# PEER expert value sum in the first token block: split between TensorE and VectorE

A Trainium2 kernel in raw Bass, reviewed for correctness before it was run.

## The reference

~~~python
import jax, jax.numpy as jnp
from jax import lax
import numpy as np
D_MODEL = 1024
BATCH = 1
SEQ = 512
DEPTH = 1
RMS_EPS = 1e-6
HG_HEADS = 4
HG_DK = 128
HG_DV = 128
HG_WIDTH = 512
HG_CHUNK = 64
RW_HEADS = 8
RW_HEAD = 64
RW_WIDTH = 512
RW_DECAY_LORA = 64
RW_AAA_LORA = 64
RW_GATE_LORA = 128
RW_GN_EPS = 64e-5
RW_COLS = 1792
IN_WIDTHS = (512, 512, 512, 512, 1792, 1024, 1024)
IN_COLS = 5888
PK_HEADS = 8
PK_DIM = 128
PK_HALF = 64
N_KEYS = 128
N_EXPERTS = 16384
PK_TOPK = 16
PEER_BLOCK = 128
PLE_DIM = 256
kernel_name = "hgrn2_rwkv7_peer_hybrid_block"
def rms_norm(x, w):
    xf = x.astype(jnp.float32)
    y = xf * lax.rsqrt(jnp.mean(xf * xf, axis=-1, keepdims=True) + RMS_EPS)
    return (y * w.astype(jnp.float32)).astype(x.dtype)
def split_cols(cols, widths):
    out, start = [], 0
    for wd in widths:
        out.append(cols[..., start:start + wd])
        start += wd
    return out
def hgrn2_mixer(q, f_logit, i_val, g_out, lb, norm_w):
    B, S, _ = q.shape
    nc = S // HG_CHUNK
    f32 = jnp.float32
    q = jax.nn.silu(q.astype(f32)) * (HG_DK ** -0.5)
    f = lb + (1.0 - lb) * jax.nn.sigmoid(f_logit.astype(f32))
    log_f = jnp.log(f)
    k = 1.0 - f
    v = i_val.astype(f32)
    def to_chunks(t, d):
        return t.reshape(B, nc, HG_CHUNK, HG_HEADS, d).transpose(1, 0, 3, 2, 4)
    qc = to_chunks(q, HG_DK)
    kc = to_chunks(k, HG_DK)
    gc = to_chunks(log_f, HG_DK)
    vc = to_chunks(v, HG_DV)
    causal = jnp.tril(jnp.ones((HG_CHUNK, HG_CHUNK), dtype=bool))[:, :, None]
    def step(state, inp):
        q_c, k_c, v_c, g_c = inp
        b = jnp.cumsum(g_c, axis=2)
        o_inter = jnp.einsum('bhtk,bhkv->bhtv', q_c * jnp.exp(b), state)
        diff = b[:, :, :, None, :] - b[:, :, None, :, :]
        dec = jnp.where(causal, jnp.exp(jnp.where(causal, diff, 0.0)), 0.0)
        att = jnp.einsum('bhtk,bhsk,bhtsk->bhts', q_c, k_c, dec)
        o_intra = jnp.einsum('bhts,bhsv->bhtv', att, v_c)
        b_last = b[:, :, -1:, :]
        new_state = jnp.exp(b_last[:, :, 0, :])[..., None] * state + jnp.einsum('bhsk,bhsv->bhkv', k_c * jnp.exp(b_last - b), v_c)
        return new_state, o_inter + o_intra
    s0 = jnp.zeros((B, HG_HEADS, HG_DK, HG_DV), f32)
    _, o = lax.scan(step, s0, (qc, kc, vc, gc))
    o = o.transpose(1, 0, 3, 2, 4).reshape(B, S, HG_HEADS, HG_DV)
    o = o * lax.rsqrt(jnp.mean(o * o, axis=-1, keepdims=True) + RMS_EPS)
    o = o.reshape(B, S, HG_WIDTH) * norm_w.astype(f32) * jax.nn.silu(g_out.astype(f32))
    return o.astype(g_out.dtype)
def rwkv7_mixer(rw, mu, w0, w2, a0, a2, g2, k_k, k_a, r_k, ln_w, ln_b):
    B, S, _ = rw.shape
    f32 = jnp.float32
    prev = jnp.pad(rw, ((0, 0), (1, 0), (0, 0)))[:, :S]
    rw = rw + (prev - rw) * mu
    r, k, v, wd, ad, gd = split_cols(rw, (RW_WIDTH, RW_WIDTH, RW_WIDTH, RW_DECAY_LORA, RW_AAA_LORA, RW_GATE_LORA))
    w_log = -jax.nn.softplus(-(w0 + jnp.tanh(wd) @ w2).astype(f32)) - 0.5
    decay = jnp.exp(-jnp.exp(w_log))
    a = jax.nn.sigmoid((a0 + ad @ a2).astype(f32))
    g = (jax.nn.sigmoid(gd) @ g2).astype(f32)
    def heads(t):
        return t.astype(f32).reshape(B, S, RW_HEADS, RW_HEAD)
    r = heads(r)
    k = heads(k)
    v = heads(v)
    decay = heads(decay)
    a = heads(a)
    kk = k * k_k.astype(f32).reshape(RW_HEADS, RW_HEAD)
    kk = kk / jnp.maximum(jnp.sqrt(jnp.sum(kk * kk, axis=-1, keepdims=True)), 1e-12)
    k = k * (1.0 + (a - 1.0) * k_a.astype(f32).reshape(RW_HEADS, RW_HEAD))
    def step(state, inp):
        r_t, w_t, k_t, v_t, kk_t, a_t = inp
        sa = jnp.einsum('bhvk,bhk->bhv', state, kk_t)
        state = state * w_t[:, :, None, :] - sa[..., None] * (kk_t * a_t)[:, :, None, :] + v_t[..., None] * k_t[:, :, None, :]
        return state, jnp.einsum('bhvk,bhk->bhv', state, r_t)
    xs = (jnp.moveaxis(r, 1, 0), jnp.moveaxis(decay, 1, 0), jnp.moveaxis(k, 1, 0), jnp.moveaxis(v, 1, 0), jnp.moveaxis(kk, 1, 0), jnp.moveaxis(a, 1, 0))
    s0 = jnp.zeros((B, RW_HEADS, RW_HEAD, RW_HEAD), f32)
    _, y = lax.scan(step, s0, xs)
    y = jnp.moveaxis(y, 0, 1)
    mean = jnp.mean(y, axis=-1, keepdims=True)
    var = jnp.mean(jnp.square(y - mean), axis=-1, keepdims=True)
    y = ((y - mean) * lax.rsqrt(var + RW_GN_EPS)).reshape(B, S, RW_WIDTH) * ln_w.astype(f32) + ln_b.astype(f32)
    bonus = jnp.sum(r * k * r_k.astype(f32).reshape(RW_HEADS, RW_HEAD), axis=-1, keepdims=True) * v
    y = (y + bonus.reshape(B, S, RW_WIDTH)) * g
    return y.astype(rw.dtype)
def peer_ffn(h, wq, sub_keys, u_emb, v_emb):
    B, S, D = h.shape
    f32 = jnp.float32
    h_blocks = h.reshape(B * S // PEER_BLOCK, PEER_BLOCK, D)
    def block(hb):
        tb = hb.shape[0]
        q = (hb @ wq).reshape(tb, PK_HEADS, 2, PK_HALF)
        sc = jnp.einsum('thcd,cnd->thcn', q, sub_keys).astype(f32)
        s_top, i_top = lax.top_k(sc, PK_TOPK)
        cand = s_top[:, :, 0, :, None] + s_top[:, :, 1, None, :]
        c_s, c_i = lax.top_k(cand.reshape(tb, PK_HEADS, PK_TOPK * PK_TOPK), PK_TOPK)
        idx1 = jnp.take_along_axis(i_top[:, :, 0], c_i // PK_TOPK, axis=-1)
        idx2 = jnp.take_along_axis(i_top[:, :, 1], c_i % PK_TOPK, axis=-1)
        idx = idx1 * N_KEYS + idx2
        gate = jax.nn.softmax(c_s, axis=-1)
        u = jnp.take(u_emb, idx, axis=0)
        act = jax.nn.gelu(jnp.einsum('td,thkd->thk', hb, u).astype(f32), approximate=False)
        v_sel = jnp.take(v_emb, idx, axis=0)
        return jnp.einsum('thk,thkd->td', (gate * act).astype(hb.dtype), v_sel)
    return lax.map(block, h_blocks).reshape(B, S, D)
def setup_inputs(seed: int = 0) -> dict:
    key = jax.random.key(seed)
    ks = jax.random.split(key, 32)
    f32 = jnp.float32
    def nrm(k, shape, scale):
        return jax.random.normal(k, shape, f32) * scale
    def gain(k, shape):
        return 1.0 + 0.02 * jax.random.normal(k, shape, f32)
    return {
        "x": nrm(ks[0], (BATCH, SEQ, D_MODEL), 1.0),
        "p": nrm(ks[1], (DEPTH, BATCH, SEQ, PLE_DIM), 1.0),
        "norm_mix_w": gain(ks[2], (DEPTH, D_MODEL)),
        "w_in": nrm(ks[3], (DEPTH, D_MODEL, IN_COLS), D_MODEL ** -0.5),
        "hg_lb": nrm(ks[4], (DEPTH + 1, HG_WIDTH), 0.1),
        "hg_norm_w": gain(ks[5], (DEPTH, HG_WIDTH)),
        "rw_mu": jax.random.uniform(ks[6], (DEPTH, RW_COLS), f32),
        "rw_w0": jax.random.uniform(ks[7], (DEPTH, RW_WIDTH), f32, minval=-5.5, maxval=-0.5),
        "rw_w2": nrm(ks[8], (DEPTH, RW_DECAY_LORA, RW_WIDTH), 0.1),
        "rw_a0": nrm(ks[9], (DEPTH, RW_WIDTH), 0.1),
        "rw_a2": nrm(ks[10], (DEPTH, RW_AAA_LORA, RW_WIDTH), 0.1),
        "rw_g2": nrm(ks[11], (DEPTH, RW_GATE_LORA, RW_WIDTH), RW_GATE_LORA ** -0.5),
        "rw_k_k": 0.85 + nrm(ks[12], (DEPTH, RW_WIDTH), 0.02),
        "rw_k_a": gain(ks[13], (DEPTH, RW_WIDTH)),
        "rw_r_k": nrm(ks[14], (DEPTH, RW_WIDTH), 0.1),
        "rw_ln_w": gain(ks[15], (DEPTH, RW_WIDTH)),
        "rw_ln_b": nrm(ks[16], (DEPTH, RW_WIDTH), 0.02),
        "w_branch_hg": nrm(ks[17], (DEPTH, HG_WIDTH, D_MODEL), HG_WIDTH ** -0.5),
        "w_branch_rw": nrm(ks[18], (DEPTH, RW_WIDTH, D_MODEL), RW_WIDTH ** -0.5),
        "w_out": nrm(ks[19], (DEPTH, D_MODEL, D_MODEL), D_MODEL ** -0.5),
        "norm_ffn_w": gain(ks[20], (DEPTH, D_MODEL)),
        "peer_wq": nrm(ks[21], (DEPTH, D_MODEL, PK_HEADS * PK_DIM), D_MODEL ** -0.5),
        "peer_keys": nrm(ks[22], (DEPTH, 2, N_KEYS, PK_HALF), PK_HALF ** -0.5),
        "peer_u": nrm(ks[23], (DEPTH, N_EXPERTS, D_MODEL), D_MODEL ** -0.5),
        "peer_v": nrm(ks[24], (DEPTH, N_EXPERTS, D_MODEL), PK_HEADS ** -0.5),
        "norm_ple_w": gain(ks[25], (DEPTH, D_MODEL)),
        "ple_proj": nrm(ks[26], (DEPTH, PLE_DIM, D_MODEL), PLE_DIM ** -0.5),
        "ple_gate": nrm(ks[27], (DEPTH, D_MODEL, D_MODEL), D_MODEL ** -0.5),
        "final_norm_w": gain(ks[28], (D_MODEL,)),
    }
def reference(x, p, norm_mix_w, w_in, hg_lb, hg_norm_w, rw_mu, rw_w0, rw_w2, rw_a0, rw_a2, rw_g2, rw_k_k, rw_k_a, rw_r_k, rw_ln_w, rw_ln_b, w_branch_hg, w_branch_rw, w_out, norm_ffn_w, peer_wq, peer_keys, peer_u, peer_v, norm_ple_w, ple_proj, ple_gate, final_norm_w):
    lower_bounds = jnp.cumsum(jax.nn.softmax(hg_lb.astype(jnp.float32), axis=0), axis=0)
    for i in range(DEPTH):
        h = rms_norm(x, norm_mix_w[i])
        cols = h @ w_in[i]
        hq, hf, hi, hgo, rw_cols, gate_hg, gate_rw = split_cols(cols, IN_WIDTHS)
        y_hg = hgrn2_mixer(hq, hf, hi, hgo, lower_bounds[i], hg_norm_w[i])
        y_rw = rwkv7_mixer(rw_cols, rw_mu[i], rw_w0[i], rw_w2[i], rw_a0[i], rw_a2[i], rw_g2[i], rw_k_k[i], rw_k_a[i], rw_r_k[i], rw_ln_w[i], rw_ln_b[i])
        merged = jax.nn.sigmoid(gate_hg) * (y_hg @ w_branch_hg[i]) + jax.nn.sigmoid(gate_rw) * (y_rw @ w_branch_rw[i])
        x = x + merged @ w_out[i]
        x = x + peer_ffn(rms_norm(x, norm_ffn_w[i]), peer_wq[i], peer_keys[i], peer_u[i], peer_v[i])
        ple_g = jax.nn.sigmoid(rms_norm(x, norm_ple_w[i]) @ ple_gate[i])
        x = x + ple_g * (p[i] @ ple_proj[i])
    return rms_norm(x, final_norm_w)
_drawn_inputs = setup_inputs
def setup_inputs(seed=0):
    import zlib
    import numpy as np
    out = dict(_drawn_inputs(seed))
    spreads = {}
    factors = {'hg_lb': 5.641,
     'hg_norm_w': 43.839,
     'rw_w2': 2.951,
     'rw_a0': 2.946,
     'rw_k_k': 126.347,
     'rw_k_a': 4.35,
     'rw_ln_w': 50.81,
     'rw_ln_b': 54.07,
     'norm_ple_w': 200.0,
     'final_norm_w': 20.478,
     'norm_ffn_w': 16.422}
    for name, (base, spread) in spreads.items():
        noise = np.random.default_rng([zlib.crc32(name.encode()), seed]).standard_normal(out[name].shape)
        drawn = base * np.exp(spread * noise) if base else spread * noise
        out[name] = __import__('jax').numpy.asarray(drawn.astype(out[name].dtype))
    for name, factor in factors.items():
        out[name] = (out[name] * factor).astype(out[name].dtype)
    return out
~~~

## The kernel before

This version passed the check below.

Parts that the change does not touch are left out, as marked.

~~~python
from contextlib import ExitStack
import concourse.bass as bass
from concourse import mybir
F32 = mybir.dt.float32
I32 = mybir.dt.int32
U32 = mybir.dt.uint32
ALU = mybir.AluOpType
ACT = mybir.ActivationFunctionType
AX = mybir.AxisListType
P = 128
SEQ = 512
D = 1024
KD = D // P
NB = SEQ // P
EPS = 1e-6
GN_EPS = 64e-5
HG_HEADS = 4
RW_HEADS = 8
PAIRS = RW_HEADS // 2
RH = 64
LEVELS = [64, 32, 16, 8, 4, 2, 1]
STRIP = 256
RING = 3
PK_HEADS = 8
N_KEYS = 128
TOPK = 16
PLE = 256
CAND = [TOPK // (i + 1) for i in range(TOPK)]
N_CAND = sum(CAND)
EXP_HALF = 0.6065306597126334
LOWEST = -3.0e38
N_CONSTANTS = 9 + 6 * len(LEVELS)
SLOT = 512
X2_AT = [3, 0, 1, 2]
COLS = {}
_at = 0
for _name, _n in [("norm_mix", 8), ("mu", 14), ("w0", 4), ("a0", 4), ("k_k", 4), ("k_a", 4), ("r_k", 4),
                  ("ln_w", 4), ("ln_b", 4), ("lb0", 4), ("lb1", 4), ("hg_norm", 4), ("norm_ple", 8)]:
    COLS[_name] = (_at, _n)
    _at += _n
N_COLS = _at
RW_STRIPS = [14, 10, 11, 8, 9, 12, 13]
FEATURE_STRIPS = RW_STRIPS + [0, 1, 2, 3, 6, 7]
TOKEN_STRIPS = [4, 5]
GATE_STRIPS = list(range(15, 23))
class Link:
    def __init__(self, eng, sem):
        self.eng, self.sem, self.n = eng, sem, 0
    def __call__(self, ins):
        ins.then_inc(self.sem, 1)
        self.n += 1
        self.eng.wait_ge(self.sem, self.n)
    def restart(self):
        self.eng.sem_clear(self.sem)
        self.n = 0
class Core:
    def __init__(self, nc, ctx):
        self.nc, self.phase_sems = nc, []
        self.const = ctx.enter_context(nc.sbuf_tensor("const", [P, 3072], F32))
        self.arena = ctx.enter_context(nc.sbuf_tensor("arena", [P, 97 * SLOT], F32))
        self.bank = [ctx.enter_context(nc.psum_tensor(f"bank{i}", [P, 512], F32)) for i in range(8)]
        at = 0
        def const(n):
            nonlocal at
            at += n
            return self.const[:, at - n:at]
        self.ident = const(P)
        self.ones_pair = const(P)
        self.ones_full = const(P)
        self.mask_t = const(len(LEVELS) * P).rearrange("p (l t) -> p l t", t=P)
        self.mask_n = const(len(LEVELS) * P).rearrange("p (l t) -> p l t", t=P)
        self.causal = const(2 * P).rearrange("p (a t) -> p a t", a=2)
        self.masks = self.const[:, 0:at]
# ... lines 74 to 80 left out
    def sem(self, name):
        self.phase_sems.append(self.nc.alloc_semaphore(name=name))
        return self.phase_sems[-1]
    def end_phase(self):
        self.nc.clear_and_free_semaphores(self.phase_sems)
        self.phase_sems = []
        self.nc.all_engine_barrier()
    def col(self, name, i):
        at, _ = COLS[name]
        return self.cols[:, at + i:at + i + 1]
    def slots(self, at, n, inner=SLOT):
        return self.arena[:, at * SLOT:(at + n) * SLOT].rearrange("p (a b) -> p a b", b=inner)
def mixer_inputs(core):
    return {
        "h_t": core.slots(0, 8), "r": core.slots(8, 4), "k": core.slots(12, 4), "v": core.slots(16, 4),
        "ld": core.slots(20, 4), "hq": core.slots(24, 4), "hgo": core.slots(28, 4), "sgd": core.slots(32, 1)[:, 0, :],
# ... lines 97 to 129 left out
def project(core, x, w_in_strips, params, w2, a2, g2):
# ... lines 131 to 180 left out
    a_link = core.sem("project_scalar_link")
    n_rw = 2 * len(RW_STRIPS)
    n_feature = 2 * len(FEATURE_STRIPS)
    rw_tiles = [(low, 12), (gd, 13)]
    for name, first in (("k", 4), ("r", 0), ("v", 8)):
        rw_tiles += [(m[name][:, j, :], first + j) for j in range(4)]
    with nc.Block() as block:
# ... lines 188 to 202 left out
        def _(pe):
# ... lines 204 to 206 left out
            for dk in range(KD):
                for b in range(NB):
                    if dk >= 2 and b == 0:
                        pe.wait_ge(h_ready, dk - 1)
                    ins = pe.transpose(bank[6 + dk % 2][:, b * P:(b + 1) * P], xs[:, b, dk * P:(dk + 1) * P], core.ident)
                ins.then_inc(turned, 1)
            pe.wait_ge(h_ready, KD)
            def strips(i, count):
                for s in range(count):
                    pe.wait_ge(strip_loaded[s], 16 * (i + 1))
                    for half in range(2):
                        tile = 2 * s + half
                        if not (isinstance(i, int) and i == 0):
                            pe.wait_ge(cols_taken, 6 * i + tile - 5)
                        for k in range(KD):
# ... lines 222 to 237 left out
            for j in range(PAIRS):
# ... lines 239 to 241 left out
                pe.matmul(bank[6 + j % 2][:], core.ones_pair, sq[:, j, :], start=True, stop=True).then_inc(norm_done, 1)
            with pe.Fori(2, len(FEATURE_STRIPS) // RING) as i:
                strips(i, RING)
            strips(len(FEATURE_STRIPS) // RING, 1)
            t = n_feature
            for n in range(len(FEATURE_STRIPS), len(FEATURE_STRIPS) + len(TOKEN_STRIPS)):
                pe.wait_ge(strip_loaded[n % RING], 16 * (n // RING + 1))
                for b in range(NB):
# ... lines 250 to 256 left out
        def _(act):
# ... lines 258 to 305 left out
            for j in range(12):
# ... lines 307 to 312 left out
                ins = act.activation(sig[:, j % 2, :], bank[t % 6][:], ACT.Sigmoid)
                if not 4 <= j < 8:
                    dest = m["hq"][:, j, :] if j < 4 else m["hgo"][:, j - 8, :]
                    ins = act.activation(dest, bank[t % 6][:], ACT.Copy)
# ... lines 317 to 325 left out
        def _(v):
# ... lines 327 to 347 left out
            top = core.stats[:, 32:36]
            link(v.tensor_tensor(top, lb0, lb1, ALU.max))
            v.tensor_tensor(lb_t[:, 0, :], lb0, top, ALU.subtract)
            v.tensor_tensor(lb_t[:, 1, :], lb1, top, ALU.subtract).then_inc(lb_diff, 1)
# ... lines 352 to 414 left out
def mix(core):
# ... lines 416 to 461 left out
    with nc.Block() as block:
# ... lines 463 to 468 left out
        def _(act):
            act.wait_ge(first_state, 1)
            act.nop().then_inc(act_end, 1)
            with act.Fori(0, NB) as c:
                act.wait_ge(pe_end, c + 1)
# ... lines 474 to 523 left out
        def _(v):
            link = Link(v, vector_link)
            v.wait_ge(first_state, 1)
            v.nop().then_inc(dve_end, 1)
            with v.Fori(0, NB) as c:
                v.wait_ge(pe_end, c + 1)
# ... lines 530 to 615 left out
        def _(pe):
            pe.wait_ge(first_state, 1)
            pe.nop().then_inc(pe_end, 1)
            with pe.Fori(0, NB) as c:
                pe.wait_ge(act_end, c + 1)
# ... lines 621 to 698 left out
                ins.then_inc(s["rhs_ready"], 1)
                pe.wait_ge(s["hg_att"], after("hg_att", c, len(LEVELS) + 1))
                for h in range(HG_HEADS):
                    to = bank[0][:, h * P:(h + 1) * P]
# ... lines 703 to 733 left out
                ins.then_inc(s["state_ready"], 1)
                pe.nop().then_inc(pe_end, 1)
def finish(core, x, w_in_strips, g2, w_branch_hg, w_branch_rw, w_out, norm_ffn, wq):
    nc = core.nc
# ... lines 738 to 747 left out
    w_out_sb = core.slots(57, 16, D)
    x2 = core.slots(41, 8, D)[:, X2_AT[0], :]
    wq_sb = core.slots(0, 16, D)
    h_tok, h_t, q_t = core.slots(33, 2, D)[:, 0, :], core.slots(28, 2, P), core.slots(49, 8)[:, :, 0:P]
# ... lines 752 to 787 left out
    with nc.Block() as block:
        @block.sync
        def _(sp):
# ... lines 791 to 803 left out
            sp.wait_ge(gates_ready, 16)
            sp.dma_start(x2, x[0:P, :]).then_inc(x_loaded, 16)
            sp.dma_start(w_out_sb, w_out.rearrange("(k p) n -> p k n", p=P)).then_inc(w_out_loaded, 16)
            sp.dma_start(wq_sb, wq.rearrange("(k p) n -> p k n", p=P)).then_inc(wq_loaded, 16)
        @block.tensor
        def _(pe):
# ... lines 810 to 859 left out
            for h in range(PK_HEADS):
# ... lines 861 to 864 left out
                for k in range(KD):
                    if h == 0 and k % 4 == 0:
                        pe.wait_ge(turned_taken, 1 + k // 4)
                    ins = pe.matmul(bank[h % 2][:, 0:P], wq_sb[:, k, h * P:(h + 1) * P], h_t[:, k, :], start=(k == 0),
# ... lines 869 to 871 left out
        def _(act):
            act.wait_ge(g2_loaded, 16)
            act.nop().then_inc(gates_taken, 4)
            with act.Fori(0, PAIRS) as j:
                one = bass.ds(j, 1)
# ... lines 877 to 892 left out
            act.wait_ge(x2_ready, 2)
            act.activation(junk, x2, ACT.Square, accum_out=ssq).then_inc(squares, 1)
            act.wait_ge(ms_ready, 1)
            act.activation(root, mean, ACT.Sqrt).then_inc(x2_rooted, 1)
# ... lines 897 to 904 left out
        def _(v):
            link = Link(v, v_link)
            v.nop().then_inc(y_done, 1)
            with v.Fori(0, PAIRS) as j:
                one = bass.ds(j, 1)
                def col(name):
                    return core.cols[:, bass.ds(j + COLS[name][0], 1)]
                y, o = m["ld"][:, one, :], m["hq"][:, one, :]
                link(v.scalar_tensor_tensor(out=rk, in0=m["r"][:, one, :], scalar=col("r_k"), in1=m["k"][:, one, :],
# ... lines 914 to 945 left out
            for half in range(2):
                v.wait_ge(out_ready, half + 1)
                part = x2[:, half * 512:(half + 1) * 512]
                v.tensor_tensor(part, part, bank[4 + half][:], ALU.add).then_inc(x2_ready, 1)
            v.wait_ge(squares, 1)
# ... lines 951 to 953 left out
            v.wait_ge(weights, 144)
            v.scalar_tensor_tensor(out=h_tok, in0=x2, scalar=rstd, in1=norm_row, op0=ALU.mult,
                                   op1=ALU.mult).then_inc(h_ready, 1)
def experts(core, x, w_out, wq, keys_t, u_emb, v_emb, ple_gate, ple_proj, p_in, final_norm, out):
# ... lines 958 to 960 left out
    turns = NB * PK_HEADS // 2
    per_block = PK_HEADS // 2
    picks = 2 * TOPK
    depth = 8
    diags = 4
    uses = picks // depth
    x2, h_tok, q_t = core.slots(41, 8, D), core.slots(33, 8, D), core.slots(49, 8)
    u_ring, v_ring = core.slots(0, 16, D), core.slots(57, 16, D)
    keys = core.slots(16, 1, 2 * N_KEYS)[:, 0, :]
    sc = core.slots(17, 1, N_KEYS)
    rest = core.slots(18, 1, N_KEYS)
    q_now = core.slots(19, 1, P)[:, 0:2, :]
    diag = core.slots(31, 1, P)
    onehot = core.arena[:, 91 * SLOT:91 * SLOT + picks * N_CAND]
    others = slice(P, SEQ)
    piece = [core.slots(75 + 4 * i, 4, STRIP) for i in range(4)]
# ... lines 977 to 992 left out
    def small(*shape, dt=F32):
# ... lines 994 to 999 left out
        if dt != F32:
            ap = ap.bitcast(dt)
        return ap if len(shape) == 1 else ap.rearrange("p (a b) -> p a b", b=shape[1])
    top, top_i, top_f = small(4, TOPK), small(4, TOPK, dt=U32), small(4, TOPK)
    cand, cand_id, cand_rest = small(2, N_CAND), small(2, N_CAND), small(2, N_CAND)
    best, best_i, best_f = small(2, TOPK), small(2, TOPK, dt=U32), small(2, TOPK)
    ids_f, shifted, weight = small(picks), small(2, TOPK), small(2, TOPK)
    total, inverse = small(2), small(2)
    gate_next, gate_now = small(2, TOPK), small(2, TOPK)
    ids = small(2, picks, dt=U32)
    dots, gelu, coef = small(2, TOPK), small(2, TOPK), small(2, TOPK)
    assert at <= 31 * SLOT
    keys_zero = core.sem("keys_zeroed")
    keys_loaded = core.sem("keys_loaded")
    ple_loaded = core.sem("ple_weights_loaded")
    u_loaded = [core.sem(f"u_row_loaded{i}") for i in range(depth)]
    v_loaded = [core.sem(f"v_row_loaded{i}") for i in range(depth)]
    u_used = core.sem("u_row_used")
    v_used = core.sem("v_row_used")
    q_staged = core.sem("query_staged")
    sc_ready = core.sem("key_scores_ready")
    sc_taken = core.sem("key_scores_taken")
    ids_ready = core.sem("ids_ready")
    shift_ready = core.sem("best_scores_shifted")
    exp_ready = core.sem("best_scores_exp")
    gelu_ready = core.sem("gelu_ready")
    coef_ready = core.sem("coefficients_ready")
    diag_ready = core.sem("diagonal_ready")
    acc_taken = core.sem("sum_taken")
    v_link = core.sem("experts_vector_link")
    carrier = core.sem("experts_gpsimd_wait_carrier")
    carrier_v = core.sem("experts_vector_wait_carrier")
    carrier_a = core.sem("experts_scalar_wait_carrier")
    branch_ready = core.sem("others_branch_ready")
    branch_used = core.sem("others_branch_used")
    merged_ready = core.sem("others_merged_ready")
    w_out_loaded = [core.sem(f"others_w_out_loaded{i}") for i in range(4)]
    wq_loaded = [core.sem(f"others_wq_loaded{i}") for i in range(4)]
    x_loaded = core.sem("others_x_loaded")
    out_ready = core.sem("others_w_out_summed")
    x2_ready = core.sem("others_x2_ready")
    squares = core.sem("others_squares_summed")
    ms_ready = core.sem("others_mean_squares_ready")
    rooted = core.sem("others_rooted")
    h_ready = core.sem("others_input_ready")
    turned = core.sem("others_input_turned")
    turned_taken = core.sem("others_input_turned_taken")
    q_ready = core.sem("others_queries_ready")
    q_taken = core.sem("others_queries_taken")
    end_free = core.sem("end_buffers_free")
    end_staged = core.sem("end_inputs_staged")
    end_squared = core.sem("end_squares_summed")
    end_ms = core.sem("end_mean_square_ready")
    end_rooted = core.sem("end_rooted")
    end_rstd_ready = core.sem("end_rstd_ready")
    end_turned = core.sem("end_inputs_turned")
    end_turned_taken = core.sem("end_inputs_turned_taken")
    end_gate = core.sem("end_gate_summed")
    end_proj = core.sem("end_proj_summed")
    end_gated = core.sem("end_gated")
    end_x = core.sem("end_x_ready")
    end_y = core.sem("end_output_ready")
    stored = core.sem("end_output_stored")
    def out_parts(q):
        return {2: range(0, 5), 3: range(5, 10), 4: range(10, 12)}.get(q, ())
    def query_heads(q):
        return {5: (0, 1), 6: (2, 3, 4), 7: (5, 6, 7)}.get(q, ())
    with nc.Block() as block:
        @block.sync
        def _(sp):
            sp.wait_ge(keys_zero, 1)
            for c in range(2):
                sp.dma_start(keys[RH * c:RH * (c + 1), c * N_KEYS:(c + 1) * N_KEYS], keys_t[c]).then_inc(keys_loaded, 16)
            for i in range(4):
                sp.wait_ge(branch_ready, 4 * (i + 1))
                sp.dma_start(piece[i], w_out.rearrange("(k p) n -> p k n", p=P)[:, :, i * STRIP:(i + 1) * STRIP],
                             ).then_inc(w_out_loaded[i], 16)
            sp.wait_ge(merged_ready, KD)
            sp.dma_start(x_others, x[P:, :].rearrange("(b p) d -> p b d", p=P)).then_inc(x_loaded, 16)
            for i in range(4):
                sp.wait_ge(out_ready, 3 * (i + 1))
                sp.dma_start(piece[i], wq.rearrange("(k p) n -> p k n", p=P)[:, :, i * STRIP:(i + 1) * STRIP],
                             ).then_inc(wq_loaded[i], 16)
            sp.wait_ge(q_ready, PK_HEADS)
            sp.dma_start(ple_gate_sb, ple_gate.rearrange("(k p) n -> p k n", p=P)).then_inc(ple_loaded, 16)
            sp.dma_start(ple_proj_sb, ple_proj.rearrange("(k p) n -> p k n", p=P)).then_inc(ple_loaded, 16)
            sp.dma_start(p_sb, p_in.rearrange("(b p) d -> p b d", p=P)).then_inc(ple_loaded, 16)
            sp.dma_start(final_row, final_norm.partition_broadcast(P)).then_inc(ple_loaded, 16)
            for b in range(NB):
                sp.wait_ge(end_y, b + 1)
                sp.dma_start(out[b * P:(b + 1) * P, :], y_all[:, b, :]).then_inc(stored, 16)
            sp.wait_ge(stored, 16 * NB)
        @block.gpsimd
        def _(gp):
            gp.memset(keys, 0.0).then_inc(keys_zero, 1)
            def gather(n, parity, half):
                for table, ring, loaded, used in ((u_emb, u_ring, u_loaded, u_used), (v_emb, v_ring, v_loaded, v_used)):
                    for k in range(half * TOPK, (half + 1) * TOPK):
                        gp.wait_ge(used, picks * n + k + 1)
                        gp.sem_inc(carrier, 1)
                        gp.indirect_dma_start(ring[:, k % depth, :], None, table,
                                              bass.IndirectOffsetOnAxis(ap=ids[:, parity, k:k + 1], axis=0),
                                              ).then_inc(loaded[k % depth], 16)
            with gp.Fori(0, turns, 2) as n:
                for parity in range(2):
# ... lines 1105 to 1109 left out
        def _(pe):
            pe.nop().then_inc(v_used, depth)
            pe.wait_ge(keys_loaded, 32)
            def key_scores(n):
# ... lines 1114 to 1166 left out
                    output(i)
                if q == 5:
                    for i in range(6):
                        turn_input(i)
                for h in query_heads(q):
                    queries(h)
            def end_inputs(b):
                pe.wait_ge(end_staged, b + 1)
                pe.wait_ge(end_free, b + 1)
                for k in range(2):
                    ins = pe.transpose(bank[7][:, k * P:(k + 1) * P], p_now[:, k * P:(k + 1) * P], core.ident)
                ins.then_inc(end_turned, 1)
                for half in range(2):
                    for k in range(4):
                        dk = 4 * half + k
                        ins = pe.transpose(bank[3 + half][:, k * P:(k + 1) * P], x_now[:, dk * P:(dk + 1) * P], core.ident)
                    ins.then_inc(end_turned, 1)
                pe.wait_ge(ple_loaded, 64)
                for half in range(2):
                    for k in range(KD):
                        if half == 0 and k % 4 == 0:
                            pe.wait_ge(end_turned_taken, 3 * b + 2 + k // 4)
                        ins = pe.matmul(bank[5 + half][:], x_t[:, k, :], ple_gate_sb[:, k, half * 512:(half + 1) * 512],
                                        start=(k == 0), stop=(k == KD - 1))
                    ins.then_inc(end_gate, 1)
            def end_projection(b):
                pe.wait_ge(end_turned_taken, 3 * b + 3)
                for half in range(2):
                    for k in range(2):
                        ins = pe.matmul(bank[(7, 3)[half]][:], p_t[:, k, :], ple_proj_sb[:, k, half * 512:(half + 1) * 512],
                                        start=(k == 0), stop=(k == 1))
                    ins.then_inc(end_proj, 1)
            def turn(n, more, ends=None):
                if more:
                    key_scores(n + 1)
                first_block = isinstance(n, int) and n < per_block
                for k in range(picks):
                    if first_block and k % TOPK == 0:
                        rest_of_finish(2 * n + k // TOPK)
                    if ends is not None and k == 0:
                        end_inputs(ends)
                    if ends is not None and k == TOPK:
                        end_projection(ends)
                    if k == 0 and not (isinstance(n, int) and n == 0):
                        pe.wait_ge(acc_taken, n)
                    pe.wait_ge(v_loaded[k % depth], 16 * (uses * n + k // depth + 1))
                    pe.wait_ge(diag_ready, picks * n + k + 1)
                    for half in range(2):
                        ins = pe.matmul(bank[half][:], diag[:, k % diags, :], v_ring[:, k % depth, half * 512:(half + 1) * 512],
                                        start=(k == 0), stop=(k == picks - 1))
                    ins.then_inc(v_used, 1)
            key_scores(0)
            for n in range(per_block):
                turn(n, True)
            def block_turns(g, last):
                for i in range(per_block):
                    turn(per_block * g + i, not (last and i == per_block - 1), g - 1 if i == 1 else None)
            with pe.Fori(1, NB - 1) as g:
                block_turns(g, False)
            block_turns(NB - 1, True)
            end_inputs(NB - 1)
            end_projection(NB - 1)
        @block.scalar
        def _(act):
            def stage_query(n):
                act.wait_ge(sc_ready, n)
                block_, pair = n // per_block, n % per_block
                act.activation(q_now, q_t[:, bass.ds(2 * pair, 2), bass.ds(block_ * P, P)], ACT.Copy).then_inc(q_staged, 1)
            def head(n, half):
                act.wait_ge(u_used, depth + picks * n + TOPK * (half + 1))
                act.activation(gelu[:, half, :], dots[:, half, :], ACT.Gelu).then_inc(gelu_ready, 1)
                act.wait_ge(coef_ready, 2 * n + half + 1)
                for k in range(TOPK * half, TOPK * (half + 1)):
                    act.wait_ge(v_used, depth + picks * n + k - diags + 1)
                    act.activation(diag[:, k % diags, :], core.ident, ACT.Copy,
                                   scale=coef[:, half, k % TOPK:k % TOPK + 1]).then_inc(diag_ready, 1)
            def softmax_exp(n):
                act.wait_ge(shift_ready, n + 1)
                act.activation(weight, shifted, ACT.Exp).then_inc(exp_ready, 1)
            def root_rest():
                act.wait_ge(ms_ready, 1)
                act.activation(root, mean, ACT.Sqrt).then_inc(rooted, 1)
            def rest_of_finish(q):
                if q == 5:
                    for i in range(6):
                        act.wait_ge(turned, i + 1)
                        b = 1 + i // 2
                        act.activation(h_t[:, 4 * (i % 2):4 * (i % 2) + 4, b * P:(b + 1) * P],
                                       bank[3 + i % 2][:].rearrange("p (k t) -> p k t", t=P), ACT.Copy).then_inc(turned_taken, 1)
                for h in query_heads(q):
                    act.wait_ge(q_ready, h + 1)
                    act.activation(q_t[:, h, others], bank[5 + h % 2][:, 0:SEQ - P], ACT.Copy).then_inc(q_taken, 1)
            stage_query(0)
            softmax_exp(0)
            for n in range(per_block):
                if n == per_block - 1:
                    act.wait_ge(q_taken, 2)
                stage_query(n + 1)
                rest_of_finish(2 * n)
                head(n, 0)
                if 2 * n == 4:
                    root_rest()
                softmax_exp(n + 1)
                rest_of_finish(2 * n + 1)
                head(n, 1)
            act.wait_ge(q_taken, PK_HEADS)
            def end_inputs(b):
                act.wait_ge(ple_loaded, 64)
                act.wait_ge(acc_taken, per_block * (b + 1))
                act.wait_ge(end_free, b + 1)
                act.sem_inc(carrier_a, 1)
                x_b = x2[:, bass.ds((b + X2_AT[0]) % NB, 1), :]
                act.activation(p_now, p_sb[:, bass.ds(b, 1), :], ACT.Copy)
                act.activation(x_now, x_b, ACT.Copy).then_inc(end_staged, 1)
                act.activation(y_all[:, bass.ds(b, 1), :], x_b, ACT.Square, accum_out=end_ssq).then_inc(end_squared, 1)
                act.wait_ge(end_turned, 3 * b + 1)
                act.activation(p_t, bank[7][:, 0:2 * P].rearrange("p (k t) -> p k t", t=P), ACT.Copy).then_inc(end_turned_taken, 1)
# ... lines 1284 to 1298 left out
            def end_norm(b):
                act.wait_ge(end_x, 2 * b + 2)
                act.wait_ge(end_squared, 2 * b + 1)
                act.sem_inc(carrier_a, 1)
                act.activation(y_all[:, bass.ds(b, 1), :], x2[:, bass.ds((b + X2_AT[0]) % NB, 1), :], ACT.Square,
                               accum_out=ssq_3).then_inc(end_squared, 1)
                act.wait_ge(end_ms, 2 * b + 2)
                act.activation(root_3, mean_3, ACT.Sqrt).then_inc(end_rooted, 1)
            def block_turns(g, last):
                for i in range(per_block):
                    n = per_block * g + i
                    more = not (last and i == per_block - 1)
                    if more:
                        stage_query(n + 1)
# ... lines 1313 to 1329 left out
        def _(v):
            link = Link(v, v_link)
            v.nop().then_inc(u_used, depth)
            v.nop().then_inc(end_free, 1)
            def select(n):
                v.wait_ge(sc_ready, n + 1)
# ... lines 1336 to 1338 left out
                for a in range(4):
                    ins = v.max(top[:, a, 0:8], sc[:, a, :])
                link(ins)
                for a in range(4):
# ... lines 1343 to 1345 left out
                for a in range(4):
                    ins = v.max(top[:, a, 8:16], rest[:, a, :])
                link(ins)
                for a in range(4):
# ... lines 1350 to 1365 left out
                for h in range(2):
                    ins = v.max(best[:, h, 0:8], cand[:, h, :])
                link(ins)
                for h in range(2):
# ... lines 1370 to 1372 left out
                for h in range(2):
                    ins = v.max(best[:, h, 8:16], cand_rest[:, h, :])
                link(ins)
                for h in range(2):
                    ins = v.max_index(best_i[:, h, 8:16], best[:, h, 8:16], cand_rest[:, h, :])
                link(ins)
                v.tensor_tensor(shifted, best, best[:, :, 0:1].to_broadcast([P, 2, TOPK]), ALU.subtract).then_inc(shift_ready, 1)
                link(v.tensor_copy(best_f, best_i))
                hot = onehot.rearrange("p (k c) -> p k c", c=N_CAND)
                link(v.tensor_tensor(hot, best_f.rearrange("p h k -> p (h k)").unsqueeze(2).to_broadcast([P, picks, N_CAND]),
                                     core.iota_cand.unsqueeze(1).to_broadcast([P, picks, N_CAND]), ALU.is_equal))
                hot4 = onehot.rearrange("p (h k c) -> p h k c", h=2, c=N_CAND)
                link(v.tensor_tensor(hot4, hot4, cand_id.unsqueeze(2).to_broadcast([P, 2, TOPK, N_CAND]), ALU.mult))
                link(v.tensor_reduce(ids_f, hot, AX.X, ALU.add))
                v.tensor_copy(ids[:, bass.ds(n % 2, 1), :], ids_f).then_inc(ids_ready, 1)
            def softmax_rest(n):
                v.wait_ge(exp_ready, n + 1)
                link(v.tensor_reduce(total, weight, AX.X, ALU.add))
                link(v.reciprocal(inverse, total))
                link(v.tensor_tensor(gate_next, weight, inverse.unsqueeze(2).to_broadcast([P, 2, TOPK]), ALU.mult))
            def merge(t):
                for which in range(2):
# ... lines 1395 to 1418 left out
            def rest_of_finish(q, k):
                if q < 2 and k % 4 == 3:
                    merge(4 * q + k // 4)
                parts = out_parts(q)
                if k % 3 == 2 and k // 3 < len(parts):
                    residual(parts[k // 3])
            def take_sum(n):
                for half in range(2):
                    v.wait_ge(v_used, depth + picks * (n + 1))
                    at = (n // per_block + X2_AT[0]) % NB
                    part = x2[:, bass.ds(at, 1), half * 512:(half + 1) * 512]
                    ins = v.tensor_tensor(part, part, bank[half][:], ALU.add)
                ins.then_inc(acc_taken, 1)
# ... lines 1432 to 1439 left out
            def end_x_half(b, half):
# ... lines 1441 to 1443 left out
                link(v.tensor_tensor(x_now[:, cols], x_now[:, cols], bank[(7, 3)[half]][:], ALU.mult))
                x_b = x2[:, bass.ds((b + X2_AT[0]) % NB, 1), cols]
                v.tensor_tensor(x_b, x_b, x_now[:, cols], ALU.add).then_inc(end_x, 1)
            def end_output(b):
                v.wait_ge(end_rstd_ready, 2 * b + 2)
                v.scalar_tensor_tensor(out=y_all[:, bass.ds(b, 1), :], in0=x2[:, bass.ds((b + X2_AT[0]) % NB, 1), :],
                                       scalar=rstd_3, in1=final_row, op0=ALU.mult, op1=ALU.mult).then_inc(end_y, 1)
            def end_step(b, q, k):
                if (q, k) == (2, 5):
                    end_mean_square(b, 0)
                if (q, k) == (2, 11):
                    end_reciprocal(b, 0)
                if q == 3 and k in (11, 13):
                    end_x_half(b, (k - 11) // 2)
                if (q, k) == (3, 15):
                    v.wait_ge(end_x, 2 * b + 2)
                    v.sem_inc(end_free, 1)
                if (q, k) == (4, 5):
                    end_mean_square(b, 1)
                if (q, k) == (4, 11):
                    end_reciprocal(b, 1)
                if (q, k) == (4, 13):
                    end_output(b)
            def dot_products(n, half, i=None, b=None):
                h = h_tok[:, bass.ds(n // per_block, 1), :]
                for k in range(half * TOPK, (half + 1) * TOPK):
                    v.wait_ge(u_loaded[k % depth], 16 * (uses * n + k // depth + 1))
                    row = u_ring[:, k % depth, :]
                    v.scalar_tensor_tensor(out=row, in0=row, scalar=1.0, in1=h, op0=ALU.mult, op1=ALU.mult,
                                           accum_out=dots[:, half, k % TOPK:k % TOPK + 1]).then_inc(u_used, 1)
                    if isinstance(n, int) and n < per_block:
                        rest_of_finish(2 * n + half, k % TOPK)
                    if k == 9 and not (isinstance(n, int) and n == 0):
                        take_sum(n - 1)
                    if i in (1, 2):
                        end_step(b, 2 * i + half, k % TOPK)
            def coefficients(n, half):
                v.wait_ge(gelu_ready, 2 * n + half + 1)
                v.tensor_tensor(coef[:, half, :], gelu[:, half, :], gate_now[:, half, :], ALU.mult).then_inc(coef_ready, 1)
            def turn(n, more, i=None, b=None):
                if not (isinstance(n, int) and n == 0):
                    v.wait_ge(coef_ready, 2 * n)
                link(v.tensor_copy(gate_now, gate_next))
                dot_products(n, 0, i, b)
                coefficients(n, 0)
                norms = isinstance(n, int) and n == 2
                if norms:
                    mean_squares()
                if more:
                    select(n + 1)
                if norms:
                    normed()
                dot_products(n, 1, i, b)
                coefficients(n, 1)
                if more:
                    softmax_rest(n + 1)
                link.restart()
            select(0)
            softmax_rest(0)
            link.restart()
            for n in range(per_block):
                turn(n, True)
            def block_turns(g, last):
                for i in range(per_block):
                    turn(per_block * g + i, not (last and i == per_block - 1), i, g - 1)
            with v.Fori(1, NB - 1) as g:
                block_turns(g, False)
            block_turns(NB - 1, True)
            take_sum(turns - 1)
            b = NB - 1
            end_mean_square(b, 0)
            end_reciprocal(b, 0)
            end_x_half(b, 0)
            end_x_half(b, 1)
            end_mean_square(b, 1)
            end_reciprocal(b, 1)
            end_output(b)
def hybrid_block(nc, x, strips, params, w2, a2, g2, w_branch_hg, w_branch_rw, w_out, norm_ffn, wq, keys_t, u_emb, v_emb,
                 ple_gate, ple_proj, p_in, final_norm, out):
    with ExitStack() as ctx:
        core = Core(nc, ctx)
        project(core, x, strips, params, w2, a2, g2)
        core.end_phase()
        mix(core)
        finish(core, x, strips, g2, w_branch_hg, w_branch_rw, w_out, norm_ffn, wq)
        experts(core, x, w_out, wq, keys_t, u_emb, v_emb, ple_gate, ple_proj, p_in, final_norm, out)
def kernel(**inputs):
    import numpy as np
    import concourse.bacc as bacc
    from concourse.bass_utils import run_bass_kernel_spmd
    a = {name: np.asarray(value) for name, value in inputs.items()}
    vectors = [a["norm_mix_w"], a["rw_mu"], a["rw_w0"], a["rw_a0"], a["rw_k_k"], a["rw_k_a"], a["rw_r_k"], a["rw_ln_w"],
               a["rw_ln_b"], a["hg_lb"][0], a["hg_lb"][1], a["hg_norm_w"], a["norm_ple_w"]]
# ... lines 1537 to 1548 left out
    args = [nc.dram_tensor(name, value.shape, mybir.dt.from_np(value.dtype), kind="ExternalInput").ap()
            for name, value in arrays.items()]
    out = nc.dram_tensor("out", (SEQ, D), F32, kind="ExternalOutput").ap()
    hybrid_block(nc, *args, out)
    result = run_bass_kernel_spmd(nc, [arrays], core_ids=[0])
    return result.results[0]["out"].reshape(1, SEQ, D)
~~~

## The change

In the four turns of the first block, twelve of the 32 gathered value rows per turn are taken off TensorE. VectorE multiplies each such row by its coefficient and adds it straight into block 0's slot of `x2`, so ScalarE builds no diagonal for it and TensorE runs no matmul. TensorE and ScalarE still step `v_used` and `diag_ready` once per row, so the ring and diagonal counts of all later turns stay unchanged. The row adds are placed after the next turn's selection and after its softmax, so that gathers and key scores keep overlapping.

~~~diff
--- before.py
+++ after.py
@@ -30,8 +30,9 @@
 EXP_HALF = 0.6065306597126334
 LOWEST = -3.0e38
 N_CONSTANTS = 9 + 6 * len(LEVELS)
 SLOT = 512
+VECTOR_ROWS = [9, 11, 13, 15, 17, 19, 21, 23, 25, 27, 29, 31]
 X2_AT = [3, 0, 1, 2]
 COLS = {}
 _at = 0
 for _name, _n in [("norm_mix", 8), ("mu", 14), ("w0", 4), ("a0", 4), ("k_k", 4), ("k_a", 4), ("r_k", 4),
@@ -1045,8 +1046,9 @@
     turned = core.sem("others_input_turned")
     turned_taken = core.sem("others_input_turned_taken")
     q_ready = core.sem("others_queries_ready")
     q_taken = core.sem("others_queries_taken")
+    v_added = core.sem("v_row_added_by_vector")
     end_free = core.sem("end_buffers_free")
     end_staged = core.sem("end_inputs_staged")
     end_squared = core.sem("end_squares_summed")
     end_ms = core.sem("end_mean_square_ready")
@@ -1059,8 +1061,12 @@
     end_gated = core.sem("end_gated")
     end_x = core.sem("end_x_ready")
     end_y = core.sem("end_output_ready")
     stored = core.sem("end_output_stored")
+    def vector_sums(n, k):
+        return isinstance(n, int) and n < per_block and k in VECTOR_ROWS
+    def vector_count(n, k):
+        return len(VECTOR_ROWS) * n + sum(row <= k for row in VECTOR_ROWS)
     def out_parts(q):
         return {2: range(0, 5), 3: range(5, 10), 4: range(10, 12)}.get(q, ())
     def query_heads(q):
         return {5: (0, 1), 6: (2, 3, 4), 7: (5, 6, 7)}.get(q, ())
@@ -1199,8 +1205,9 @@
             def turn(n, more, ends=None):
                 if more:
                     key_scores(n + 1)
                 first_block = isinstance(n, int) and n < per_block
+                last_row = max(k for k in range(picks) if not vector_sums(n, k))
                 for k in range(picks):
                     if first_block and k % TOPK == 0:
                         rest_of_finish(2 * n + k // TOPK)
                     if ends is not None and k == 0:
@@ -1208,13 +1215,17 @@
                     if ends is not None and k == TOPK:
                         end_projection(ends)
                     if k == 0 and not (isinstance(n, int) and n == 0):
                         pe.wait_ge(acc_taken, n)
+                    if vector_sums(n, k):
+                        pe.wait_ge(v_added, vector_count(n, k))
+                        pe.nop().then_inc(v_used, 1)
+                        continue
                     pe.wait_ge(v_loaded[k % depth], 16 * (uses * n + k // depth + 1))
                     pe.wait_ge(diag_ready, picks * n + k + 1)
                     for half in range(2):
                         ins = pe.matmul(bank[half][:], diag[:, k % diags, :], v_ring[:, k % depth, half * 512:(half + 1) * 512],
-                                        start=(k == 0), stop=(k == picks - 1))
+                                        start=(k == 0), stop=(k == last_row))
                     ins.then_inc(v_used, 1)
             key_scores(0)
             for n in range(per_block):
                 turn(n, True)
@@ -1236,8 +1247,11 @@
                 act.wait_ge(u_used, depth + picks * n + TOPK * (half + 1))
                 act.activation(gelu[:, half, :], dots[:, half, :], ACT.Gelu).then_inc(gelu_ready, 1)
                 act.wait_ge(coef_ready, 2 * n + half + 1)
                 for k in range(TOPK * half, TOPK * (half + 1)):
+                    if vector_sums(n, k):
+                        act.nop().then_inc(diag_ready, 1)
+                        continue
                     act.wait_ge(v_used, depth + picks * n + k - diags + 1)
                     act.activation(diag[:, k % diags, :], core.ident, ACT.Copy,
                                    scale=coef[:, half, k % TOPK:k % TOPK + 1]).then_inc(diag_ready, 1)
             def softmax_exp(n):
@@ -1479,8 +1493,19 @@
                         end_step(b, 2 * i + half, k % TOPK)
             def coefficients(n, half):
                 v.wait_ge(gelu_ready, 2 * n + half + 1)
                 v.tensor_tensor(coef[:, half, :], gelu[:, half, :], gate_now[:, half, :], ALU.mult).then_inc(coef_ready, 1)
+            def add_rows(n, half):
+                if not any(vector_sums(n, k) for k in range(TOPK * half, TOPK * (half + 1))):
+                    return
+                v.wait_ge(coef_ready, 2 * n + half + 1)
+                for k in range(TOPK * half, TOPK * (half + 1)):
+                    if vector_sums(n, k):
+                        v.wait_ge(v_loaded[k % depth], 16 * (uses * n + k // depth + 1))
+                        x_b = x2[:, X2_AT[0], :]
+                        v.scalar_tensor_tensor(out=x_b, in0=v_ring[:, k % depth, :], scalar=coef[:, half, k % TOPK:k % TOPK + 1],
+                                               in1=x_b, op0=ALU.mult, op1=ALU.add).then_inc(v_added, 1)
+                        v.wait_ge(v_added, vector_count(n, k))
             def turn(n, more, i=None, b=None):
                 if not (isinstance(n, int) and n == 0):
                     v.wait_ge(coef_ready, 2 * n)
                 link(v.tensor_copy(gate_now, gate_next))
@@ -1492,12 +1517,14 @@
                 if more:
                     select(n + 1)
                 if norms:
                     normed()
+                add_rows(n, 0)
                 dot_products(n, 1, i, b)
                 coefficients(n, 1)
                 if more:
                     softmax_rest(n + 1)
+                add_rows(n, 1)
                 link.restart()
             select(0)
             softmax_rest(0)
             link.restart()
~~~

## The check

The check is the build for the chip, then a run in the instruction-level simulator with its race detector on. The run must end, and the outputs must be finite and agree with the reference within bounds. The ways it can end:

A. it passes
B. a data race: two accesses to the same memory (SBUF, PSUM or DRAM) that nothing orders, a PSUM bank conflict among them
C. a semaphore race: a wait that different increments can meet, or an increment or clear that is not ordered with a wait and can change what the wait sees
D. deadlock or hang: instructions wait on each other for ever, whether the build finds the cycle, the simulator stops, or the run times out
E. NaN or inf turns up in an output or on the way
F. wrong values: finite, but they differ from the reference by more than the check allows
G. a read of memory that was never written or still holds another tile's data, or an access out of bounds
H. the build refuses the kernel: no space, an operand or instruction that the hardware rules do not allow, or a check of the builder such as low-precision accumulation
I. the chip stops the program with an error

## The review, before the run

**Cross-engine order in turn 2 (least trusted).** The change adds a dependency: TensorE cannot pass a vector row until VectorE has added it (`pe.wait_ge(v_added, vector_count(n, k))`). ScalarE's diagonal ring follows TensorE through `act.wait_ge(v_used, depth + picks * n + k - diags + 1)`. So ScalarE's `head(n, 0)` now depends on `add_rows(n, 0)`.

For n = 2 the orders are:
- VectorE: `dot_products(2, 0)`, `coefficients(2, 0)`, `mean_squares()`, `select(3)`, `normed()`, then `add_rows(2, 0)`.
- ScalarE: `head(2, 0)`, then `root_rest()`, which issues the Sqrt with `.then_inc(rooted, 1)`.
- TensorE: rows 0 to 8, then row 9 waits for `v_added` >= 12*2 + 1 = 25.

With numbers, `v_used` starts at 8 and gains 64 from turns 0 and 1. After rows 0 to 8 of turn 2 it stands at 81. ScalarE's row 12 needs 8 + 64 + 12 - 3 = 81 and goes through; row 13 is a nop. Row 14 needs 83, meaning rows 0 to 10 are used. Row 9 must therefore be released by `add_rows(2, 0)`.

The body of `normed()` is left out. It must consume the root, because `h_ready` has to precede the input transposes at q = 5, and `rooted` is raised only in `root_rest()`. Even if that wait sat in `mean_squares()`, it would still come before `add_rows(2, 0)`.

The cycle is: VectorE waits for `rooted`; ScalarE waits at row 14 before `root_rest()`; TensorE waits at row 9 for `v_added`; the 25th increment lies behind VectorE's wait. GpSimd cannot break it. In the old version the `v_used` waits of `head(2, 0)` needed only TensorE matmuls, so the order was harmless.

**Turns 0, 1 and 3.** No such cycle. `select(n + 1)` needs `key_scores(n + 1)`, fed by `stage_query(n + 1)`, which precedes `head(n, 0)`. `softmax_rest(n + 1)` needs `softmax_exp(n + 1)`, which lies between the two heads, after `add_rows(n, 0)` has released the first. Value row 15 needs only row 7 used, and row 31 needs row 23, which is already added in order.

**Nop increments.** `act.nop().then_inc(diag_ready, 1)` follows an activation that increments the same semaphore, and `pe.nop().then_inc(v_used, 1)` follows a matmul. The Trainium skill's PSUM page says a nop's increment can fire while earlier engine work is still in flight. Row 9's nop could then meet row 8's wait on `diag_ready`. This is a real second concern on the chip. The passing version already ends a loop with `pe.nop().then_inc(pe_end, 1)` after matmuls, which suggests the check may tolerate the form, though there it is a separate semaphore.

**`x2` block 0.** VectorE alone writes it here, through `take_sum` and `add_rows`. Each add is followed by `v.wait_ge(v_added, ...)`, and linked instructions separate `take_sum(n - 1)` from `add_rows(n, 0)`. ScalarE's later read waits for `acc_taken` >= 4, raised by `take_sum(3)` after all adds. Safe. `residual` serves the other blocks' slots.

**`v_ring`.** VectorE waits on the same `v_loaded` count TensorE used. Reuse goes through `v_added`, TensorE's nop and `v_used`. Safe apart from the nop question.

**`coef`.** `add_rows` waits for `coef_ready` >= 2n + half + 1. The next overwrite is later on the same engine, behind the `v.wait_ge(v_added, ...)` that follows each add. Safe.

**Counts.** `v_added` has 12 increments per turn and 48 in total, matching `vector_count`. `v_used` and `diag_ready` keep 32 per turn.

**Accumulation group.** Row 0 stays on TensorE with `start`. `last_row` is 30 in the first block and 31 elsewhere. Safe.

**Numerics and shapes.** The row times a [P, 1] coefficient plus `x2` is fp32 over 1024 columns, the same sum in another order. The added buffers are all written before use.

Chances: A 6%, B 3%, C 13%, D 74%, E 1%, F 1%, G 1%, H 1%, I 0%.

Forecast: D.

## The result

The version failed with a semaphore race.

~~~text
SemaphoreRace: Activation (I-5777) increments semaphore 204:diagonal_ready from 9 to 10 and is not ordered after PE (I-3552)'s wait for it >= 6, which can be met by Activation (I-5770) (incremented it to 6) and also by this update: on hardware the wait may pass after either.
~~~

## The repair

A later version passed the same check. Against the failing version:

~~~diff
--- before.py
+++ after.py
@@ -25,19 +25,19 @@
 N_KEYS = 128
 TOPK = 16
 PLE = 256
 CAND = [TOPK // (i + 1) for i in range(TOPK)]
 N_CAND = sum(CAND)
 EXP_HALF = 0.6065306597126334
 LOWEST = -3.0e38
 N_CONSTANTS = 9 + 6 * len(LEVELS)
 SLOT = 512
-VECTOR_ROWS = [9, 11, 13, 15, 17, 19, 21, 23, 25, 27, 29, 31]
+VECTOR_ROWS = [8, 10, 12, 14, 16, 18, 20, 22, 24, 26, 28, 30]
 X2_AT = [3, 0, 1, 2]
 COLS = {}
 _at = 0
 for _name, _n in [("norm_mix", 8), ("mu", 14), ("w0", 4), ("a0", 4), ("k_k", 4), ("k_a", 4), ("r_k", 4),
                   ("ln_w", 4), ("ln_b", 4), ("lb0", 4), ("lb1", 4), ("hg_norm", 4), ("norm_ple", 8)]:
     COLS[_name] = (_at, _n)
     _at += _n
 N_COLS = _at
 RW_STRIPS = [14, 10, 11, 8, 9, 12, 13]
@@ -1058,18 +1058,25 @@
     end_turned_taken = core.sem("end_inputs_turned_taken")
     end_gate = core.sem("end_gate_summed")
     end_proj = core.sem("end_proj_summed")
     end_gated = core.sem("end_gated")
     end_x = core.sem("end_x_ready")
     end_y = core.sem("end_output_ready")
     stored = core.sem("end_output_stored")
     def vector_sums(n, k):
         return isinstance(n, int) and n < per_block and k in VECTOR_ROWS
+    def tensor_rows(n):
+        return [k for k in range(picks) if not vector_sums(n, k)]
+    def diagonal(n, k):
+        return tensor_rows(n).index(k)
+    def diagonals_before(n):
+        few = picks - len(VECTOR_ROWS)
+        return few * n if isinstance(n, int) and n < per_block else picks * n - (picks - few) * per_block
     def vector_count(n, k):
         return len(VECTOR_ROWS) * n + sum(row <= k for row in VECTOR_ROWS)
     def out_parts(q):
         return {2: range(0, 5), 3: range(5, 10), 4: range(10, 12)}.get(q, ())
     def query_heads(q):
         return {5: (0, 1), 6: (2, 3, 4), 7: (5, 6, 7)}.get(q, ())
     with nc.Block() as block:
         @block.sync
         def _(sp):
@@ -1200,38 +1207,41 @@
                 for half in range(2):
                     for k in range(2):
                         ins = pe.matmul(bank[(7, 3)[half]][:], p_t[:, k, :], ple_proj_sb[:, k, half * 512:(half + 1) * 512],
                                         start=(k == 0), stop=(k == 1))
                     ins.then_inc(end_proj, 1)
             def turn(n, more, ends=None):
                 if more:
                     key_scores(n + 1)
                 first_block = isinstance(n, int) and n < per_block
-                last_row = max(k for k in range(picks) if not vector_sums(n, k))
+                last_row = tensor_rows(n)[-1]
                 for k in range(picks):
                     if first_block and k % TOPK == 0:
                         rest_of_finish(2 * n + k // TOPK)
                     if ends is not None and k == 0:
                         end_inputs(ends)
                     if ends is not None and k == TOPK:
                         end_projection(ends)
                     if k == 0 and not (isinstance(n, int) and n == 0):
                         pe.wait_ge(acc_taken, n)
                     if vector_sums(n, k):
-                        pe.wait_ge(v_added, vector_count(n, k))
-                        pe.nop().then_inc(v_used, 1)
                         continue
                     pe.wait_ge(v_loaded[k % depth], 16 * (uses * n + k // depth + 1))
-                    pe.wait_ge(diag_ready, picks * n + k + 1)
+                    pe.wait_ge(diag_ready, diagonals_before(n) + diagonal(n, k) + 1)
+                    if vector_sums(n, k - 1):
+                        pe.wait_ge(v_added, vector_count(n, k - 1))
                     for half in range(2):
-                        ins = pe.matmul(bank[half][:], diag[:, k % diags, :], v_ring[:, k % depth, half * 512:(half + 1) * 512],
+                        ins = pe.matmul(bank[half][:], diag[:, diagonal(n, k) % diags, :], v_ring[:, k % depth, half * 512:(half + 1) * 512],
                                         start=(k == 0), stop=(k == last_row))
-                    ins.then_inc(v_used, 1)
+                    if vector_sums(n, k - 1):
+                        ins.then_inc(v_used, 2)
+                    else:
+                        ins.then_inc(v_used, 1)
             key_scores(0)
             for n in range(per_block):
                 turn(n, True)
             def block_turns(g, last):
                 for i in range(per_block):
                     turn(per_block * g + i, not (last and i == per_block - 1), g - 1 if i == 1 else None)
             with pe.Fori(1, NB - 1) as g:
                 block_turns(g, False)
             block_turns(NB - 1, True)
@@ -1243,22 +1253,25 @@
                 act.wait_ge(sc_ready, n)
                 block_, pair = n // per_block, n % per_block
                 act.activation(q_now, q_t[:, bass.ds(2 * pair, 2), bass.ds(block_ * P, P)], ACT.Copy).then_inc(q_staged, 1)
             def head(n, half):
                 act.wait_ge(u_used, depth + picks * n + TOPK * (half + 1))
                 act.activation(gelu[:, half, :], dots[:, half, :], ACT.Gelu).then_inc(gelu_ready, 1)
                 act.wait_ge(coef_ready, 2 * n + half + 1)
                 for k in range(TOPK * half, TOPK * (half + 1)):
                     if vector_sums(n, k):
-                        act.nop().then_inc(diag_ready, 1)
                         continue
-                    act.wait_ge(v_used, depth + picks * n + k - diags + 1)
-                    act.activation(diag[:, k % diags, :], core.ident, ACT.Copy,
+                    d = diagonal(n, k)
+                    if d >= diags:
+                        act.wait_ge(v_used, depth + picks * n + tensor_rows(n)[d - diags] + 1)
+                    elif not (isinstance(n, int) and n == 0):
+                        act.wait_ge(v_used, depth + picks * (n - 1) + tensor_rows(n - 1)[d - diags] + 1)
+                    act.activation(diag[:, d % diags, :], core.ident, ACT.Copy,
                                    scale=coef[:, half, k % TOPK:k % TOPK + 1]).then_inc(diag_ready, 1)
             def softmax_exp(n):
                 act.wait_ge(shift_ready, n + 1)
                 act.activation(weight, shifted, ACT.Exp).then_inc(exp_ready, 1)
             def root_rest():
                 act.wait_ge(ms_ready, 1)
                 act.activation(root, mean, ACT.Sqrt).then_inc(rooted, 1)
             def rest_of_finish(q):
                 if q == 5:
~~~

## Which parts matter

Each of these was run through the same check:

- only the part of the repair at lines 34 to 34 (from `VECTOR_ROWS = [9, 11, 13, 15, 17, 19, 21, 23, 25, 27, 29, 31]`) of the failing version: failed with a semaphore race, as before
- only the part of the repair at lines 1067 to 1067 (from `def vector_count(n, k):`) of the failing version: failed with a semaphore race, as before
- the repair without its part at lines 34 to 34 (from `VECTOR_ROWS = [9, 11, 13, 15, 17, 19, 21, 23, 25, 27, 29, 31]`) of the failing version: deadlocked ("DeadlockException: Deadlock detected! / simulate(): machine quiescent with 8 timeline(s) still parked — deadlock: /   core 0 I-2675: parked on SemWait { wait: SyncWait { sync_type: semaphore, id: 222, ant_name: Some("others_w_out_summed"), wait_mode: sem_ge_imm, wait_value: Some(6), wait_reg: None }, receive_overhead_ns: 0 }")
- the repair without its part at lines 1209 to 1209 (from `last_row = max(k for k in range(picks) if not vector_sums(n, k))`) of the failing version: passed the check
- the repair without its part at lines 1220 to 1228 (from `pe.wait_ge(v_added, vector_count(n, k))`) of the failing version: failed with a semaphore race ("SemaphoreRace: PE (I-3563) increments semaphore 195:v_row_used from 16 to 17 and is not ordered after Activation (I-5772)'s wait for it >= 13, which can be met by PE (I-3549) (incremented it to 13) and also by this update: on hardware the wait may pass after either.")
- the repair without its part at lines 1252 to 1255 (from `act.nop().then_inc(diag_ready, 1)`) of the failing version: failed with a semaphore race, as before

## Why

**The fault.** The change makes two engines count a skipped row with a `nop` on a semaphore that their engine instructions also increment. On ScalarE the line is `act.nop().then_inc(diag_ready, 1)`. On TensorE it is `pe.nop().then_inc(v_used, 1)`. Row order in the code does not make such an increment wait for the activations or matmuls before it.

**The message, counted in turn 0.** Rows 0 to 8 are tensor rows, so their activations take `diag_ready` from 0 to 9. Row 9 is the first vector row, and its `nop` is the update "from 9 to 10" (I-5777). Counting back with one wait before each activation, I-5776 is row 8, I-5774 row 7, I-5772 row 6 and I-5770 row 5. Row 5 is the one that "incremented it to 6".

The last wait on ScalarE before the `nop` belongs to row 8: `v_used` >= 8 + 0 + 8 - 4 + 1 = 13. That count means TensorE has finished rows 0 to 4 and passed its waits for `diag_ready` up to 5. Nothing orders the `nop` after TensorE's next wait, `pe.wait_ge(diag_ready, picks * n + k + 1)` for row 5, which asks for 6. With five activations complete, either row 5 or the `nop` can supply the sixth increment. Row 9's `nop` has no wait of its own to prevent that.

**What the repair does.**
- ScalarE now only continues on a vector row, so every `diag_ready` increment comes from an activation. TensorE waits for `diagonals_before(n) + diagonal(n, k) + 1`, and the diagonal ring is indexed by `diagonal(n, k) % diags`. A count then names one finished diagonal. This is a cure, not a silenced check. The repair without lines 1252 to 1255 still races.
- TensorE drops its `nop`. It waits for `v_added` before the following matmul, which then raises `v_used` by 2 on completion. The repair without lines 1220 to 1228 races on `v_used`: row 8's `nop` (16 to 17) can meet ScalarE's wait for 13. So the same form of race stood on that semaphore too.
- `VECTOR_ROWS` moves to even rows, so each vector row has a tensor row after it in its turn. This does not cure the race: applied alone, it races as before. It is needed by the step of 2. With odd rows, row 31 is never counted and turn 0 leaves `v_used` at 8 + 31 = 39. On VectorE, `take_sum(0)` stands inside turn 1 and waits for 40 before it raises `acc_taken`. On TensorE, row 0 of turn 1 waits for `acc_taken` >= 1 before its matmul. VectorE waits for TensorE's next increment, and TensorE waits for VectorE. The printed parked wait, `others_w_out_summed` >= 6, fits a stop before the second half of turn 1.
- The helper definitions alone change nothing. The `last_row` rewrite has no effect: the repair without it passed.

**Not settled.** The review's cycle in turn 2 is neither shown nor excluded by a run. The failing version stopped on the race. In the repair, ScalarE's row 15 needs only `v_used` >= 8 + 64 + 8 = 80, so `head(2, 0)` no longer depends on `add_rows(2, 0)`. The deadlocked partial repair fits turn 1 and is a different cycle.

## On a chip

It can do harm on a chip: the Trainium skill's PSUM page says an increment on a `nop` can fire while earlier engine work is in flight. By the code, row 9's `nop` could then satisfy TensorE's row 8 wait while that diagonal is still being written, giving a wrong sum. TensorE's `nop` on `v_used` could likewise release a ring row to the gather too early; no hardware run is shown.

## The review in hindsight

The review named the cause and chose another letter. Under "Nop increments" it wrote that "Row 9's nop could then meet row 8's wait on `diag_ready`", which is the reported kind of race on the reported semaphore.

It then discounted the point: the older `pe.nop().then_inc(pe_end, 1)` "suggests the check may tolerate the form". That step was not checked. In the code printed, `pe_end` is raised only by nops, so no engine instruction's increment is mixed in. `diag_ready` and `v_used` mix the two kinds, with a `nop` after engine instructions. The review saw the difference ("there it is a separate semaphore") and did not follow it.

Counting turn 0 would have shown the missing order. The wait before row 9's `nop` is row 8's, for `v_used` >= 13, which covers TensorE only through row 4. The waits for 6 to 9 are left open.

The forecast cycle lies in turn 2, two turns after the race, and rests on a wait for `rooted` inside `normed()` or `mean_squares()`, whose bodies are left out. Its arithmetic for ScalarE's row 14 (83) is right, but no run shows the cycle. Even granting it, the earlier race was the better candidate for the first failure.

## What to carry to other kernels

When a change skips work but keeps a running count, look at what carries the replacement increment. A `nop` that follows engine instructions raising the same semaphore, with no wait that covers them and no drain between, can be counted ahead of them, so put the skipped count on a later engine instruction that also waits for the replacing work, or drop the count and renumber every wait and ring index that depends on it. If one instruction carries two counts, check that every skipped item has such an instruction after it before anyone waits for the total: here the repair with odd rows left the last row uncounted and deadlocked. An older `nop` increment that passes is no precedent if its semaphore has no other kind of increment.
